# A change to a kernel

A Trainium2 kernel in Tile. Each change is traced through the code before it is run; then its result is given, and at the end why.

## The inputs

From the reference program:

~~~python
D_MODEL = 1024
BATCH = 1
SEQ = 256
DEPTH = 2
N_HEADS = 16
HEAD_DIM = D_MODEL // N_HEADS
CONV_WIDTH = 31
D_FF = ((8 * D_MODEL // 3) + 127) // 128 * 128
N_EXPERTS = 8
TOP_K = 2
Q_BLOCK = 128
EPS = 1e-6
N_A_LAYERS = (DEPTH + 1) // 2
N_B_LAYERS = DEPTH - N_A_LAYERS
N_DENSE = (DEPTH + 1) // 2
N_MOE = DEPTH // 2
FORGET_BIAS_MEAN = 2.0
N_MIXERS = 2
N_POOL_LAYERS = (DEPTH + 1) // 2
N_ATTN_LAYERS = DEPTH // 2
POOL_WINDOWS = (2, 4, 8, 16)
N_POOL_GROUPS = len(POOL_WINDOWS)
POOL_GC = D_MODEL // N_POOL_GROUPS
HEAD_DIM_2 = 64
N_HEADS_2 = D_MODEL // HEAD_DIM_2
N_KV_HEADS = 4
N_GROUPS = N_HEADS_2 // N_KV_HEADS
WINDOW = 128
BLOCK = 128
QKV_DIM = (N_HEADS_2 + 2 * N_KV_HEADS) * HEAD_DIM_2
D_FF_2 = 2816
CONV_W = 3
RMS_EPS = 1e-6
_drawn_inputs = setup_inputs
def setup_inputs(seed=0):
    out = dict(first_inputs(seed))
    for name, value in second_inputs(seed + 1).items():
        if name != "x":
            out[name + "_2"] = value
    return out
def setup_inputs(seed=0):
    import zlib
    import numpy as np
    out = dict(_drawn_inputs(seed))
    spreads = {}
    factors = {'pool_b_2': 2.817, 'attn_b_qkv_2': 4.136, 'ffn_conv_b_2': 3.291}
    for name, (base, spread) in spreads.items():
        noise = np.random.default_rng([zlib.crc32(name.encode()), seed]).standard_normal(out[name].shape)
        drawn = base * np.exp(spread * noise) if base else spread * noise
        out[name] = jnp.asarray(drawn.astype(out[name].dtype))
    for name, factor in factors.items():
        out[name] = (out[name] * factor).astype(out[name].dtype)
    return out
~~~

## The kernel

This version passes the check below. Parts that the changes do not touch are left out, as marked.

~~~python
import numpy as np
import concourse.bass as bass
import concourse.tile as tile
from concourse import mybir
F32 = mybir.dt.float32
F32R = mybir.dt.float32r
I32 = mybir.dt.int32
AF = mybir.ActivationFunctionType
ALU = mybir.AluOpType
AX = mybir.AxisListType
PSUM = bass.MemoryType.PSUM
P = 128
S = 256
D = 1024
NT = D // P
FF = 2816
NP_FF = FF // 256
EPS = 1e-6
NEG = -1.0e30
NE = 8
# ... lines 21 to 27 stand in the diff
CONST_A = [(n, 8) for n in VECS] + [
    ("cbin", 16), ("cwdw", 8 * TAPS), ("cbdw", 8), ("lng", 8), ("lnb", 8), ("cbo", 8),
    ("ident", 128), ("one", 128)]
CONST_B = [("pb", 8), ("psc", 8), ("bq", 8), ("bk", 2), ("bv", 256), ("sink", 16),
           ("fw0", 132), ("fb0", 44), ("fw1", 132), ("fb1", 44), ("bf", 1), ("rb", 8),
           ("wf", 128), ("rw", 64), ("triu", 128), ("strict", 128), ("cmask", 128),
           ("iota", 128), ("dist", 384), ("lt8", 64)]
def offsets(layout):
    off, n = {}, 0
    for name, w in layout:
        off[name] = (n, w)
        n += w
    return off, n
OFF_A, NA = offsets(CONST_A)
OFF_B, NB = offsets(CONST_B)
QPERM = [h for i in range(4) for h in (i, 4 + i)] + [h for i in range(4) for h in (8 + i, 12 + i)]
ATT1 = "q0 q1 s0 v00 v01 t0 s1 p0 q2 v10 t1 s2 p1 v11 q3 o0 t2 s3 p2 o1 o2:0123 t3 o2:45+ p3 o2:67+ o3".split()
ATT2 = "q0 q1 s0 v q2 t0 s1 p0 q3 t1 s2 p1 o0 t2 s3 p2 o1 o2:0123 t3 o2:45+ p3 o2:67+ o3".split()
def unit_plan():
    u = []
    for p in range(4):
        u.append(("conv", "colm", "conv_w_in", 1024 + 256 * p))
        u.append(("conv", "colm", "conv_w_in", 256 * p))
    for p in range(4):
        u.append(("conv", "row", "conv_w_out", 256 * p))
    def ffn(ph, gate, up, g0, u0, down):
        for p in range(NP_FF):
            u.append((ph, "col", gate, g0 + 256 * p))
            u.append((ph, "col", up, u0 + 256 * p))
            if p > 1:
                u.append((ph, "row", down, 256 * (p - 2)))
        for p in (NP_FF - 2, NP_FF - 1):
            u.append((ph, "row", down, 256 * p))
    ffn("ffn", "gate", "up", 0, 0, "down")
    for p in range(4):
        u.append(("att", "col", "w_kvf", 256 * p))
    for what in ATT1:
        if what[0] == "q":
            u.append(("att", "col", "w_q", 256 * int(what[1])))
        elif what[0] == "v":
            u.append(("att", "half", "w_kvf", (4 * int(what[2]), 1024 + 512 * int(what[1]))))
        elif what[0] == "o" and what[-1] != "+":
            u.append(("att", "row", "w_o", 256 * int(what[1])))
    for e in range(NE):
        for c in range(5):
            for w in ("mgate", "mup"):
                for k0 in (0, 4):
                    u.append(("moe", "half", (w, e), (k0, 512 * c)))
            for r in range(2):
                u.append(("moe", "row", ("mdown", e), 512 * c + 256 * r))
        u.append(("moe", "col", ("mgate", e), 2560))
        u.append(("moe", "col", ("mup", e), 2560))
        u.append(("moe", "row", ("mdown", e), 2560))
    u.append(("pool", "pool", "pool", 0))
    ffn("ffa", "in0", "in0", FF, 0, "out0")
    u.append(("at2", "col", "qkv", 1024))
    for what in ATT2:
        if what[0] == "q":
            u.append(("at2", "colq", "qkv", int(what[1])))
        elif what[0] == "v":
            u.append(("at2", "col", "qkv", 1280))
        elif what[0] == "o" and what[-1] != "+":
            u.append(("at2", "rowq", "o2", int(what[1])))
    ffn("ffb", "in1", "in1", FF, 0, "out1")
    return u
PLAN = unit_plan()
def moe_unit(e, c, part):
    return e * EXP_UNITS + 6 * c + part
def moe_order():
    seq = [(e, c) for e in range(NE) for c in range(6)]
    out = []
    for i, (e, c) in enumerate(seq):
        out += [moe_unit(e, c, q) for q in range(4 if c < 5 else 2)]
        if i:
            pe, pc = seq[i - 1]
            out += [moe_unit(pe, pc, q) for q in ((4, 5) if pc < 5 else (2,))]
    pe, pc = seq[-1]
    out += [moe_unit(pe, pc, 2)]
    return out
BAND = -1
def consumption(phases):
    order = []
    base = {}
    for i, (ph, *_r) in enumerate(PLAN):
        base.setdefault(ph, i)
    for ph in ("conv", "ffn", "att", "moe", "pool", "ffa", "at2", "ffb"):
        if ph not in phases:
            continue
        idx = [i for i, r in enumerate(PLAN) if r[0] == ph]
        if ph == "moe":
            order += [base["moe"] + k for k in moe_order()]
        elif ph == "pool":
# ... lines 120 to 123 left out
def pack_weights(I):
    src = {
        "conv_w_in": I["conv_w_in"][0], "conv_w_out": I["conv_w_out"][0],
        "gate": I["ffn_w_gate"][0], "up": I["ffn_w_up"][0], "down": I["ffn_w_down"][0],
# ... lines 128 to 138 left out
    for i, (_ph, kind, name, a) in enumerate(PLAN):
# ... lines 140 to 147 left out
        elif kind == "colm":
            dst.reshape(P, 2, 8, P)[...] = w[:, a:a + 256].reshape(8, P, 2, P).transpose(1, 2, 0, 3)
        elif kind == "colq":
            n = 256 * a
            dst.reshape(P, 8, 256)[...] = w[:, cols[n:n + 256]].reshape(8, P, 256).transpose(1, 0, 2)
        elif kind == "half":
            k0, n0 = a
            dst.reshape(P, 4, 512)[...] = \
                w[k0 * P:(k0 + 4) * P, n0:n0 + 512].reshape(4, P, 512).transpose(1, 0, 2)
        elif kind == "row":
            dst.reshape(P, 2, 1024)[...] = w[a:a + 256].reshape(2, P, 1024).transpose(1, 0, 2)
        elif kind == "rowq":
# ... lines 160 to 185 left out
def pack_consts(I):
# ... lines 187 to 194 left out
    c.update({
# ... lines 196 to 200 left out
        "cwdw": I["conv_w_dw"][0].reshape(TAPS, 8, P).transpose(2, 1, 0).reshape(P, 8 * TAPS),
        "cbdw": vec(I["conv_b_dw"][0]), "lng": vec(I["conv_ln_g"][0]), "lnb": vec(I["conv_ln_b"][0]),
# ... lines 203 to 217 left out
    I = {k: np.asarray(v) for k, v in I.items()}
# ... lines 219 to 221 left out
class Stream:
    def __init__(self, nc, pools, ws, band, order, native):
        self.nc, self.ws, self.band, self.order, self.native = nc, ws, band, order, native
        self.rawp, self.hp, self.lp = pools
        self.raw, self.hi, self.lo = {}, {}, {}
        self.nload = self.nh = self.nl = self.pos = 0
        self.beyond = set()
    def load(self, room=None):
# ... lines 230 to 234 left out
            t = self.rawp.tile([P, 2048], F32, name="raw")
        else:
            self.beyond.add(i)
# ... lines 238 to 241 left out
        self.raw[i] = t
# ... lines 243 to 245 left out
            self.raw[i] = self.rawp.tile([P, 2048], F32, name="raw")
# ... lines 247 to 254 left out
    def h(self, most=9):
        while most and self.nh < min(len(self.order), self.pos + HL_BUFS + 1):
            i = self.nh
            if i not in self.native:
                if i not in self.raw:
                    break
                most -= 1
                self.hi[i] = self.hp.tile([P, 2048], F32R, name="wh")
                self.nc.scalar.activation(out=self.hi[i], in_=self.raw[i], func=AF.Copy)
            self.nh += 1
    def l(self, most=9):
        while most and self.nl < min(self.nh, self.pos + HL_BUFS):
            i = self.nl
            if i not in self.native:
                most -= 1
                t = self.lp.tile([P, 2048], F32R, name="wl")
                self.nc.vector.tensor_tensor(out=t, in0=self.raw.pop(i), in1=self.hi[i].bitcast(F32),
                                             op=ALU.subtract)
# ... lines 273 to 277 left out
        return (self.raw[i], None) if i in self.native else (self.hi[i], self.lo[i])
# ... lines 279 to 296 left out
class Builder:
    def __init__(self, tc, A, phases, dump, ctx):
# ... lines 299 to 302 left out
        self.rawp = ep(tc.tile_pool(name="rawp", bufs=RAW_BUFS))
# ... lines 304 to 306 left out
        self.wk = ep(tc.tile_pool(name="wk", bufs=2))
        self.sm = ep(tc.tile_pool(name="sm", bufs=3))
        self.dram = ep(tc.tile_pool(name="dram", bufs=1, space=bass.MemoryType.DRAM))
        self.ps = ep(tc.tile_pool(name="ps", bufs=4, space=PSUM))
# ... lines 311 to 318 left out
        native = {i for i, o in enumerate(order) if o == BAND or PLAN[o][2] == "conv_w_in"}
        self.st = Stream(nc, (self.rawp, self.hp, self.lp), A["ws"], A["band"], order, native)
# ... lines 321 to 331 left out
    def c(self, name, i=0, n=None):
        if name in OFF_A:
            t, (o, w) = self.ca, OFF_A[name]
        else:
            t, (o, w) = self.cb, OFF_B[name]
        if n is None:
            return t[:, o:o + w]
        return t[:, o + i:o + i + n]
    def big(self, dt, name):
        return self.b8.tile([P, 2048], dt, name=name, tag="b8")
    def bank(self, tag, dt=F32):
        return self.ps.tile([P, 512], dt, name="ps_" + tag, tag=tag)
# ... lines 344 to 349 left out
    def unit_B(self, tag, xs):
        H, L = self.st.cur()
        ps = self.bank(tag)
# ... lines 353 to 362 left out
    def acc_new(self):
        return [self.bank("acc") for _ in range(4)]
    def unit_down(self, acc, acts, first, last, tiles=range(NT)):
        units = [self.st.cur(i) for i in range(len(acts))]
        for j in tiles:
            o = acc[j // 2][:, (j % 2) * S:(j % 2 + 1) * S]
            for i, (xh, xl) in enumerate(acts):
                H, L = units[i]
                for m in range(2):
                    w = slice(m * 1024 + j * P, m * 1024 + j * P + P)
                    a = slice(m * S, (m + 1) * S)
                    self.mm3(o, H[:, w], L[:, w], xh[:, a], xl[:, a],
                             first and i == 0 and m == 0 and j % 2 == 0, last and i == len(acts) - 1 and m == 1)
    def parts(self):
        t = self.wk.tile([P, 1024], F32R, name="parts", tag="y4", bufs=4)
        return t[:, 0:512], t[:, 512:1024]
    def split(self, src, h, l):
        self.nc.scalar.activation(out=h, in_=src, func=AF.Copy)
        self.nc.vector.tensor_tensor(out=l, in0=src, in1=h.bitcast(F32), op=ALU.subtract)
    def rows(self, t, b):
        return t[:, b * 512:(b + 1) * 512]
    def x2(self, b):
        return self.x[:, 2 * b:2 * b + 2, :].rearrange("p a s -> p (a s)")
    def sum_mm(self, ps, col, sq, b, first, last):
        for jj in range(2):
            for t in range(2):
                self.mm(ps[:, col + 2 * t:col + 2 * t + 2],
                        sq[:, jj * S + t * P:jj * S + t * P + P], self.one[:, 0:2],
                        first and b == 0 and jj == 0 and t == 0, last and b == 3 and jj == 1 and t == 1)
    def sums_pe(self, tiles):
        ps = self.bank("g")
# ... lines 394 to 396 left out
    def sums(self, total):
        ps = self.bank("g")
# ... lines 399 to 401 left out
    def plus(self, t, u):
        self.nc.vector.tensor_tensor(out=t, in0=t, in1=u, op=ALU.add)
# ... lines 404 to 410 left out
    def rstd(self, ss):
        v = self.sm.tile([P, 2], F32, name="v")
        self.nc.vector.tensor_scalar(v, ss, 1.0 / D, EPS, op0=ALU.mult, op1=ALU.add)
# ... lines 414 to 416 left out
    def rsqrt(self, v, n=2):
# ... lines 418 to 421 left out
        nc.vector.tensor_scalar(y.bitcast(I32), yi, -1, 0x5F3759DF, op0=ALU.mult, op1=ALU.add)
        for _ in range(3):
# ... lines 424 to 428 left out
            nc.vector.scalar_tensor_tensor(y2, b, 1.5, y, op0=ALU.add, op1=ALU.mult)
            y = y2
        return y
    def bcast(self, r, name="rb", tag="g"):
        return self.bcast_out(self.bcast_mm(r, tag), name)
    def bcast_mm(self, r, tag):
        ps = self.bank(tag)
# ... lines 436 to 438 left out
    def bcast_out(self, ps, name="rb"):
        rb = self.wk.tile([P, S], F32, name=name, tag="rb")
        self.nc.scalar.activation(out=rb, in_=ps[:, :S], func=AF.Copy)
        return rb
    def rb2(self, rb):
        return rb[:, None, :].to_broadcast([P, 2, S])
    def v2(self, t):
        return t.rearrange("p (a s) -> p a s", a=2)
    def square(self, b):
        sq = self.wk.tile([P, 512], F32, name="sq", tag="w1", bufs=4)
        self.nc.scalar.activation(out=sq, in_=self.x2(b), func=AF.Square)
        return sq
    def gained_h(self, b, gain, xs):
        for j in (2 * b, 2 * b + 1):
            self.nc.scalar.activation(out=xs[0][:, j * S:(j + 1) * S], in_=self.x[:, j, :], func=AF.Copy,
                                      scale=self.c(gain, j, 1))
    def gained_l(self, b, gain, xs):
        for j in (2 * b, 2 * b + 1):
            w = slice(j * S, (j + 1) * S)
            self.nc.vector.scalar_tensor_tensor(xs[1][:, w], self.x[:, j, :], self.c(gain, j, 1),
                                                xs[0][:, w].bitcast(F32), op0=ALU.mult, op1=ALU.subtract)
    def added(self, acc, bias=None):
        def upd(b):
            if bias is None:
                self.nc.vector.tensor_tensor(out=self.x2(b), in0=self.x2(b), in1=acc[b], op=ALU.add)
                return
            for j in (2 * b, 2 * b + 1):
                self.nc.vector.scalar_tensor_tensor(
                    self.x[:, j, :], acc[b][:, (j % 2) * S:(j % 2 + 1) * S],
                    self.c(bias, j, 1), self.x[:, j, :], op0=ALU.add, op1=ALU.add)
        return upd
    def residual(self, upd, gain):
        xs = (self.big(F32R, "xh"), self.big(F32R, "xl")) if gain else None
        sqs = []
        for b in range(4):
            if upd is not None:
                upd(b)
            if xs:
                self.gained_h(b, gain, xs)
                if b:
                    self.gained_l(b - 1, gain, xs)
            if b > 1:
                self.plus(sqs[0], sqs[b - 1])
            sqs.append(self.square(b))
        if xs:
            self.gained_l(3, gain, xs)
        total = self.fold(self.plus(sqs[0], sqs[3]))
        if xs:
            self.st.h()
            self.st.l(1)
        return xs, total
    def conv(self):
        nc, st = self.nc, self.st
        W = TAPS - 1 + S
        xg = self.big(F32, "xg")
        self.table(AF.Sigmoid)
        sqs = []
        for b in range(4):
            sqs.append(self.square(b))
            for j in (2 * b, 2 * b + 1):
                nc.vector.tensor_scalar(xg[:, j * S:(j + 1) * S], self.x[:, j, :], self.c("gm0", j, 1), None,
                                        op0=ALU.mult)
            if b:
                self.plus(sqs[0], sqs[b])
        r = self.stats(self.fold(sqs[0]))
        xr = self.big(F32, "xr")
        cc = self.big(F32, "cc")
        def product(ps, unit, m, x):
            for k in range(NT):
                w = m * 1024 + k * P
                self.mm(ps[:, m * S:(m + 1) * S], unit[:, w:w + P], x[:, k * S:(k + 1) * S], k == 0, k == NT - 1)
        def diag(p):
            out = []
            for k0 in range(0, PE_TAPS[p], 8):
                dg = self.big(F32, "dg")
                n = min(8, PE_TAPS[p] - k0)
                for m in range(2):
                    for k in range(n):
                        i = m * n + k
                        nc.scalar.activation(out=dg[:, i * P:(i + 1) * P], in_=self.ident, func=AF.Copy,
                                             scale=self.c("cwdw", (2 * p + m) * TAPS + k0 + k, 1))
# ... lines 520 to 525 stand in the diff
                    for k in range(n):
                        i = m * n + k
                        self.mm(ps[:, m * S:(m + 1) * S], dg[:, i * P:(i + 1) * P],
                                up[:, m * W + k0 + k:m * W + k0 + k + S],
                                k0 + k + m == 0, k0 + k == PE_TAPS[p] - 1)
            return ps
        def out(p, m):
            return cc[:, (2 * p + m) * S:(2 * p + m + 1) * S]
        def glu(p, gps, aps, up, m):
            w = slice(m * S, (m + 1) * S)
            t = self.wk.tile([P, S], F32, name="gs")
            g, a = gps[:, w], aps[:, w]
            if p == 0:
                nc.vector.tensor_tensor(out=t, in0=g, in1=rb, op=ALU.mult)
                a = self.wk.tile([P, S], F32, name="us")
                nc.vector.tensor_tensor(out=a, in0=aps[:, w], in1=rb, op=ALU.mult)
                g = t
# ... lines 543 to 556 stand in the diff
            up = self.wk.tile([P, 2 * W], F32, name="up", tag="w1", bufs=4)
            for m in range(2):
                nc.gpsimd.memset(up[:, m * W:m * W + TAPS - 1], 0.0)
            return up
        def token_sums(ps, col, tile, start, stop):
            for jj in range(2):
                for t in range(2):
                    self.mm(ps[:, col + 2 * t:col + 2 * t + 2], tile[:, jj * S + t * P:jj * S + t * P + P],
                            self.one[:, 0:2], start and jj + t == 0, stop and jj + t == 2)
# ... lines 566 to 572 stand in the diff
        for p in range(4):
            dg = diag(p)
# ... lines 575 to 603 stand in the diff
            st.adv()
            lin = st.cur()[0]
# ... lines 606 to 636 stand in the diff
            token_sums(ss, 4, sq[b], b == 0, False)
# ... lines 638 to 643 stand in the diff
        d = self.sm.tile([P, 2], F32, name="dmu")
        nc.vector.tensor_scalar(d, ss[:, 0:4:2], 1.0 / D, None, op0=ALU.mult)
        v = self.sm.tile([P, 2], F32, name="v")
        nc.vector.tensor_scalar(v, ss[:, 4:8:2], 1.0 / D, EPS, op0=ALU.mult, op1=ALU.add)
        d2 = self.sm.tile([P, 2], F32, name="dmu2")
        nc.vector.scalar_tensor_tensor(d2, d, -1.0, d, op0=ALU.mult, op1=ALU.mult)
        nc.vector.tensor_tensor(out=v, in0=v, in1=d2, op=ALU.add)
        r = self.rsqrt(v)
        rb = self.bcast(r)
        nc.vector.tensor_tensor(out=d, in0=d, in1=r, op=ALU.mult)
        drb = self.bcast(d)
        sh, sl = self.big(F32R, "sh"), self.big(F32R, "sl")
        for b in range(4):
            nc.vector.tensor_tensor(out=self.v2(self.rows(cc, b)), in0=self.v2(self.rows(cc, b)),
                                    in1=self.rb2(rb), op=ALU.mult)
            nc.vector.tensor_tensor(out=self.v2(self.rows(cc, b)), in0=self.v2(self.rows(cc, b)),
                                    in1=self.rb2(drb), op=ALU.subtract)
            for j in (2 * b, 2 * b + 1):
                o = cc[:, j * S:(j + 1) * S]
                nc.scalar.activation(out=o, in_=o, func=AF.Silu, scale=self.c("lng", j, 1),
                                     bias=self.c("lnb", j, 1))
            nc.scalar.activation(out=self.rows(sh, b), in_=self.rows(cc, b), func=AF.Copy)
            if b < 2:
                st.l(1)
            nc.vector.tensor_tensor(out=self.rows(sl, b), in0=self.rows(cc, b),
                                    in1=self.rows(sh, b).bitcast(F32), op=ALU.subtract)
        st.h()
        st.l()
        acc = self.acc_new()
        for p in range(2):
            self.unit_down(acc, [(self.rows(sh, p), self.rows(sl, p))], p == 0, False)
            st.done()
        self.unit_down(acc, [(self.rows(sh, p), self.rows(sl, p)) for p in (2, 3)], False, True)
        st.adv()
        st.adv()
        return acc
    def ffn(self, xs, total, conv=None):
        nc, st = self.nc, self.st
        acc = None
        prev = None
        rb = None
        def scaled(ps, name):
            t = self.wk.tile([P, 512], F32, name=name)
            nc.vector.tensor_tensor(out=self.v2(t), in0=self.v2(ps), in1=self.rb2(rb), op=ALU.mult)
            st.h()
            st.l()
            return t
        def convolved(ps, tile0, name):
            W = S + 2
            up = self.wk.tile([P, 2 * W], F32, name="cu", tag="w1", bufs=4)
            u3 = up.rearrange("p (a w) -> p a w", a=2)
            nc.gpsimd.memset(u3[:, :, 0:2], 0.0)
            nc.vector.tensor_tensor(out=u3[:, :, 2:W], in0=self.v2(ps), in1=self.rb2(rb), op=ALU.mult)
            o = self.wk.tile([P, 512], F32, name=name)
            for m in range(2):
                nc.scalar.activation(out=o[:, m * S:(m + 1) * S], in_=up[:, m * W:m * W + S], func=AF.Identity,
                                     scale=self.c(f"fw{conv}", 3 * (tile0 + m), 1),
                                     bias=self.c(f"fb{conv}", tile0 + m, 1))
            st.h()
            st.l()
            for k in (1, 2):
                for m in range(2):
                    q = o[:, m * S:(m + 1) * S]
                    nc.vector.scalar_tensor_tensor(q, up[:, m * W + k:m * W + k + S],
                                                   self.c(f"fw{conv}", 3 * (tile0 + m) + k, 1), q,
                                                   op0=ALU.mult, op1=ALU.add)
            return o
        def gate_out(p, gps):
            t = scaled(gps, "gs") if conv is None else convolved(gps, 22 + 2 * p, "gs")
            sg = self.wk.tile([P, 512], F32, name="sg")
            nc.scalar.activation(out=sg, in_=t, func=AF.Silu)
            return sg
        pend = []
        for p in range(NP_FF):
            gps = self.unit_B("g", xs)
            st.adv()
            if p:
                sg = gate_out(p, gps)
                ups = self.unit_B("g", xs)
            else:
# ... lines 724 to 726 left out
                rb = self.bcast(r)
                sg = gate_out(p, gps)
            st.adv()
            u = scaled(ups, "us") if conv is None else convolved(ups, 2 * p, "us")
            nc.vector.tensor_tensor(out=u, in0=u, in1=sg, op=ALU.mult)
            ah, al = self.parts()
            nc.scalar.activation(out=ah, in_=u, func=AF.Copy)
            if len(pend) == 2:
                if acc is None:
                    acc = self.acc_new()
                self.unit_down(acc, [pend.pop(0)], p == 2, False)
                st.adv()
                st.h()
            nc.vector.tensor_tensor(out=al, in0=u, in1=ah.bitcast(F32), op=ALU.subtract)
            st.l()
            pend.append((ah, al))
        self.unit_down(acc, pend, False, True)
        st.adv()
        st.adv()
        return acc
    def unit_A(self, ps, xs, t, k0, nk, n, first, last):
        H, L = self.st.cur()
        for k in range(nk):
            a = slice((k0 + k) * S + t * P, (k0 + k) * S + t * P + P)
            w = slice(k * n, (k + 1) * n)
            self.mm3(ps, xs[0][:, a], xs[1][:, a], H[:, w], L[:, w], first and k == 0, last and k == nk - 1)
    def scaled_rows(self, ps, dst, rb):
        self.nc.vector.tensor_tensor(out=self.v2(dst), in0=self.v2(ps), in1=self.rb2(rb), op=ALU.mult)
    def gates_f(self, xs, rb, wfh, wfl):
        nc = self.nc
        ps = self.bank("g")
# ... lines 758 to 761 left out
        z = self.wk.tile([16, S], F32, name="fz", tag="w1", bufs=4)
        nc.vector.tensor_tensor(out=z, in0=ps[:16, :S], in1=rb[:16, :], op=ALU.mult)
        nc.vector.tensor_scalar(z, z, self.c("bf")[:16, :], None, op0=ALU.add)
        e = self.wk.tile([16, S], F32, name="fe", tag="w1", bufs=4)
        nc.scalar.activation(out=e, in_=z, func=AF.Abs)
        nc.scalar.activation(out=e, in_=e, func=AF.Exp, scale=-1.0)
        nc.scalar.activation(out=e, in_=e, func=AF.Ln, bias=1.0)
        nc.vector.scalar_tensor_tensor(z, z, 0.0, e, op0=ALU.min, op1=ALU.subtract)
        return z
    def gates_cum_a(self, lt):
        nc = self.nc
        ps = self.bank("g")
# ... lines 774 to 778 left out
    def gates_cum_b(self, ls):
        nc = self.nc
        tri = self.c("triu")
        ps = self.bank("g")
# ... lines 783 to 789 left out
        pt = self.bank("g")
# ... lines 791 to 793 left out
        ct = self.wk.tile([16, S], F32, name="ct", tag="w1", bufs=4)
# ... lines 795 to 798 left out
    def gates_rows(self, dram, pair):
        t = self.wk.tile([P, 512], F32, name="ck", tag=("us", "sg")[pair % 2])
# ... lines 801 to 803 left out
    def att_scores(self, q, qo, kt, ko, g, begin, sinks=None):
        out, prev = [], None
        for i in range(4):
            half = slice(64 * (i % 2), 64 * (i % 2) + 64)
            ps = self.bank("g")
# ... lines 809 to 817 left out
            out.append(s)
        self.softmax_norm(*prev)
        return out
    def softmax_exp(self, s, nm, sink):
        nc = self.nc
        d = self.sm.tile([P, 2], F32, name="den", bufs=4)
        for t in range(2):
            w = slice(0, P) if t == 0 else slice(P, 384)
            nc.scalar.activation(out=s[:, w], in_=s[:, w], func=AF.Exp, bias=nm[:, t:t + 1],
                                 accum_out=d[:, t:t + 1])
        es = None
        if sink is not None:
            es = self.sm.tile([P, 2], F32, name="es", bufs=4)
            nc.scalar.activation(out=es, in_=nm, func=AF.Exp, bias=sink)
        return d, es
    def softmax_norm(self, s, ds):
        nc = self.nc
        d, es = ds
        if es is not None:
            nc.vector.tensor_tensor(out=d, in0=d, in1=es, op=ALU.add)
# ... lines 838 to 842 left out
    def att_transpose(self, s, pt, tag):
        nc = self.nc
        ps = self.bank(tag)
# ... lines 846 to 848 left out
        nc.scalar.activation(out=pt, in_=ps[:, 0:384], func=AF.Copy)
    def att_values(self, pts, v, vo):
        ps = self.bank("g")
# ... lines 852 to 859 left out
    def att1(self, upd):
        nc, st = self.nc, self.st
# ... lines 862 to 864 left out
        nc.scalar.activation(out=self.identr, in_=self.ident, func=AF.Copy)
        nc.scalar.activation(out=self.cmaskr, in_=self.c("cmask"), func=AF.Copy)
# ... lines 867 to 872 left out
        for p in range(4):
            pss.append(self.unit_B("g", kv))
# ... lines 875 to 879 left out
            if p == 1:
                rb = self.bcast(r)
                self.scaled_rows(pss[0], self.rows(kt, 0), rb)
# ... lines 883 to 886 left out
            self.scaled_rows(pss[p], self.rows(kt, p), rb)
# ... lines 888 to 897 left out
        def v_unit(c, half):
            if half == 0:
                vps[c] = [self.bank("acc") for _ in range(2)]
# ... lines 901 to 903 left out
            if half == 1:
                for t in range(2):
                    nc.scalar.activation(out=v3[:, t, 512 * c:512 * c + 512], in_=vps[c][t], func=AF.Copy,
                                         scale=r[:, t:t + 1])
        def q_unit(g):
            ps = self.unit_B("g", mx)
            st.adv()
            q = self.wk.tile([P, 512], F32, name="gs")
            nc.vector.scalar_tensor_tensor(self.v2(q), self.v2(ps), HEAD_SCALE, self.rb2(rb),
                                           op0=ALU.mult, op1=ALU.mult)
            return q
        def begin(h, ps):
            for c0 in (0, S):
                self.mm(ps[:, c0:c0 + P], self.identr, self.cmaskr, False, True)
            s = self.wk.tile([P, 384], F32, name="s", tag="w1", bufs=4)
# ... lines 919 to 921 left out
            for t in range(2):
                w = slice(0, P) if t == 0 else slice(P, 384)
                nc.vector.scalar_tensor_tensor(s[:, w], ps[:, w], cq[:, 16 * t + h:16 * t + h + 1],
                                               c[:, o:o + P + t * P], op0=ALU.add, op1=ALU.subtract)
# ... lines 926 to 936 left out
    def att_core(self, order, q_unit, v_unit, scores, values):
        st = self.st
        q, ss, pts, os, acc = {}, {}, {}, {}, None
        for n, what in enumerate(order):
# ... lines 941 to 947 left out
            elif what[0] == "v":
# ... lines 949 to 952 left out
            elif what[0] == "s":
                ss[g] = scores(g, q.pop(g))
            elif what[0] == "t":
                pts[g] = []
                for i in range(4):
                    if i % 2 == 0:
                        pair = self.wk.tile([P, 768], F32, name="pt", tag="y4", bufs=4)
                    pt = pair[:, 384 * (i % 2):384 * (i % 2) + 384]
                    self.att_transpose(ss[g][i], pt, "acc" if acc is None else "g")
                    pts[g].append(pt)
# ... lines 963 to 965 left out
            elif what[0] == "p":
                os[g] = self.att_values(pts.pop(g), *values(g))
            else:
                if acc is None:
                    acc = self.acc_new()
                tiles = [int(c) for c in what[3:].rstrip("+")] or range(NT)
                self.unit_down(acc, [os[g]], g == 0, g == 3, tiles)
# ... lines 973 to 978 left out
        return acc
    def router(self, upd, gather_start):
# ... lines 981 to 985 left out
        lps = self.bank("g")
        hps = {}
        sqs = []
        def products(b):
            for j in (2 * b, 2 * b + 1):
# ... lines 991 to 993 left out
                for t in range(2):
                    if j % 4 == 0:
                        hps[t, j // 4] = self.bank("acc" if j else "g")
                    a = slice(j * S + t * P, j * S + t * P + P)
                    nc.tensor.transpose(hps[t, j // 4][:, (j % 4) * P:(j % 4 + 1) * P], xg[:, a], self.ident)
        for b in range(4):
            if upd is not None:
                upd(b)
            sqs.append(self.square(b))
            for j in (2 * b, 2 * b + 1):
                o = xg[:, j * S:(j + 1) * S]
                if j % 2:
                    nc.scalar.activation(out=o, in_=self.x[:, j, :], func=AF.Copy, scale=self.c("gf1", j, 1))
# ... lines 1007 to 1018 left out
        for t in range(2):
            nc.vector.scalar_tensor_tensor(lg[:, 8 * t:8 * t + 8], lps[:, 8 * t:8 * t + 8], r[:, t:t + 1],
                                           self.c("rb"), op0=ALU.mult, op1=ALU.add)
        for q in range(2):
            for t in range(2):
                w = slice(1024 * t + 512 * q, 1024 * t + 512 * q + 512)
                nc.scalar.activation(out=hh[:, w], in_=hps[t, q], func=AF.Copy, scale=r[:, t:t + 1])
        def low():
            for q in range(2):
                for t in range(2):
                    w = slice(1024 * t + 512 * q, 1024 * t + 512 * q + 512)
                    nc.vector.scalar_tensor_tensor(hl[:, w], hps[t, q], r[:, t:t + 1], hh[:, w].bitcast(F32),
                                                   op0=ALU.mult, op1=ALU.subtract)
# ... lines 1032 to 1048 left out
        for t in range(2):
            nc.vector.tensor_tensor(out=c1[t], in0=c1[t], in1=c2[t], op=ALU.add)
        for t in range(2):
            nc.vector.tensor_reduce(out=rank[t], in_=m8(c1[t]), op=ALU.add, axis=AX.X)
        for t in range(2):
            nc.vector.tensor_scalar(sel[:, 8 * t:8 * t + 8], rank[t], 1.5, None, op0=ALU.is_lt)
        pps = self.bank("g")
# ... lines 1056 to 1061 left out
        cps = self.bank("g")
        self.mm(cps[:, 0:8], self.one, sel[:, 0:8], True, False)
        self.mm(cps[:, 0:8], self.one, sel[:, 8:16], False, True)
# ... lines 1065 to 1069 left out
        nc.vector.tensor_copy(out=cnt[:, 0:8], in_=cps[:, 0:8])
        nc.vector.tensor_reduce(out=cnt[:, 8:9], in_=cps[:, 0:8], op=ALU.max, axis=AX.X)
        self.cnt = cnt
        def gates():
            for t in range(2):
# ... lines 1075 to 1078 left out
                nc.scalar.activation(out=ex, in_=l, func=AF.Exp, bias=nm)
# ... lines 1080 to 1086 left out
    def moe(self, upd):
        nc, st = self.nc, self.st
        iota = self.c("iota")
        xg = {}
        def gather_start(p, sel, pos):
            m = self.wk.tile([P, 512], F32R, name="selm", tag="us")
# ... lines 1093 to 1098 left out
        def gather_step(p, b, which=(0, 1)):
            m = xg[p][2]
            for i in which:
                h = (hh, hl)[i]
                ps = self.bank("acc")
# ... lines 1104 to 1108 left out
                nc.scalar.activation(out=self.rows(xg[p][i], b), in_=ps, func=AF.Copy)
        def gates_pos(e):
            sg = self.wk.tile([P, S], F32, name="sgt", tag="w1", bufs=4)
            for t in range(2):
                c = 8 * t + e
                nc.vector.tensor_scalar(sg[:, t * P:(t + 1) * P], iota, pos[:, c:c + 1], gate[:, c:c + 1],
                                        op0=ALU.is_equal, op1=ALU.mult)
            return sg
        def gates_T(sg):
            ps = self.bank("acc")
            for t in range(2):
                nc.tensor.transpose(ps[:, t * P:(t + 1) * P], sg[:, t * P:(t + 1) * P], self.ident)
            o = self.wk.tile([P, S], F32, name="sgT", tag="rb")
            nc.scalar.activation(out=o, in_=ps[:, :S], func=AF.Copy)
            return o
        def scatter_step(y, sgT, b):
            ps = self.bank("acc")
# ... lines 1126 to 1128 left out
            nc.vector.tensor_tensor(out=self.x2(b), in0=self.x2(b), in1=ps, op=ALU.add)
# ... lines 1130 to 1155 left out
        nc.vector.tensor_scalar(self.pos2, pos, -float(P), None, op0=ALU.add)
# ... lines 1157 to 1160 left out
        todo = []
        def down(ah, al, e, c, ahead=True):
            nonlocal yps
            if c == 0:
                yps = [self.bank("acc") for _ in range(2)]
            nm = 4 if c < 5 else 2
            for u in range(nm // 2):
                H, L = st.cur()
                for mm in range(2):
# ... lines 1170 to 1172 left out
                    last = c == 5 and m == nm - 1
                    for q in range(2):
                        w = slice(mm * 1024 + q * 512, mm * 1024 + q * 512 + 512)
                        self.mm3(yps[q], ah[:, a], al[:, a], H[:, w], L[:, w], first, last)
# ... lines 1177 to 1180 left out
            if c == 5:
                y = self.wk.tile([P, 1024], F32, name="y", tag="y4", bufs=4)
                for q in range(2):
                    nc.scalar.activation(out=y[:, 512 * q:512 * q + 512], in_=yps[q], func=AF.Copy)
                todo.append((y, sgT[e]))
        def transposed(a, n):
            ps = self.bank("acc")
# ... lines 1188 to 1193 left out
        for i, (e, c) in enumerate(seq):
            n = 512 if c < 5 else 256
            xh, xl, _m = xg[e // 2]
            gps = self.bank("g")
            unit_rows(gps, xh, xl, e, n, c == 5)
            g = self.wk.tile([P, 512], F32, name="gs")
# ... lines 1200 to 1203 left out
            while todo:
                scatter(*todo.pop())
# ... lines 1206 to 1216 left out
            ups = self.bank("g")
            unit_rows(ups, xh, xl, e, n, c == 5)
            a = self.wk.tile([P, 512], F32, name="sg")
# ... lines 1220 to 1230 left out
        y, w = todo.pop()
        return lambda b: scatter_step(y, w, b)
    def overflow(self, hh, hl, sel, gate, pos):
# ... lines 1234 to 1238 left out
        def expert(e):
            m = self.wk.tile([P, S], F32R, name="selm", tag="us")
            sg = self.wk.tile([P, S], F32, name="sgt", tag="w1", bufs=4)
            for t in range(2):
# ... lines 1243 to 1245 left out
                nc.vector.tensor_scalar(sg[:, t * P:(t + 1) * P], iota, pc, gate[:, bass.ds(e + 8 * t, 1)],
                                        op0=ALU.is_equal, op1=ALU.mult)
            xg = self.wk.tile([P, 1024], F32, name="xg2", tag="y4", bufs=4)
            for q in range(2):
                ps = self.bank("acc")
# ... lines 1251 to 1259 left out
            ps = self.bank("acc")
            for t in range(2):
                nc.tensor.transpose(ps[:, t * P:(t + 1) * P], sg[:, t * P:(t + 1) * P], self.ident)
            sgT = self.wk.tile([P, S], F32, name="sgT", tag="rb")
            nc.vector.tensor_copy(out=sgT, in_=ps[:, :S])
            yps = [self.bank("acc") for _ in range(2)]
# ... lines 1266 to 1270 left out
            for c in range(6):
# ... lines 1272 to 1274 left out
                for which in range(2):
                    ps = self.bank("g")
# ... lines 1277 to 1283 left out
                    res.append(ps)
                g = self.wk.tile([P, 512], F32, name="gs")
                nc.scalar.activation(out=g[:, :n], in_=res[0][:, :n], func=AF.Silu)
                nc.vector.tensor_tensor(out=g[:, :n], in0=res[1][:, :n], in1=g[:, :n], op=ALU.mult)
                ps = self.bank("g")
                for k in range(n // P):
                    nc.tensor.transpose(ps[:, k * P:(k + 1) * P], g[:, k * P:(k + 1) * P], self.ident)
                a = self.wk.tile([P, 512], F32, name="sg")
# ... lines 1292 to 1299 left out
            y = self.wk.tile([P, 1024], F32, name="y", tag="y4", bufs=4)
            for q in range(2):
                nc.vector.tensor_copy(out=y[:, 512 * q:512 * q + 512], in_=yps[q])
            for b in range(4):
                ps = self.bank("g")
# ... lines 1305 to 1307 left out
                nc.vector.tensor_tensor(out=self.x2(b), in0=self.x2(b), in1=ps, op=ALU.add)
# ... lines 1309 to 1323 left out
    def pool(self, upd0):
        nc, st = self.nc, self.st
# ... lines 1326 to 1330 left out
        ss = self.bank("acc")
# ... lines 1332 to 1338 left out
        def mixed(b):
            ps = self.bank("g")
# ... lines 1341 to 1345 left out
            zps.append(ps)
        st.h(1)
        for b in range(4):
# ... lines 1349 to 1352 left out
            sqs.append(self.square(b))
            for j in (2 * b, 2 * b + 1):
                w, g = slice(j * S, (j + 1) * S), self.gg[:, j:j + 1]
                nc.scalar.activation(out=xh[:, w], in_=self.x[:, j, :], func=AF.Copy, scale=g)
                nc.vector.scalar_tensor_tensor(xl[:, w], self.x[:, j, :], g, xh[:, w].bitcast(F32),
                                               op0=ALU.mult, op1=ALU.subtract)
            for j in (2 * b, 2 * b + 1):
                nc.scalar.activation(out=self.x[:, j, :], in_=self.x[:, j, :], func=AF.Copy,
                                     scale=self.c("gfin", j, 1))
# ... lines 1362 to 1367 left out
        nc.vector.tensor_scalar(v[:, 0:2], ss[:, 0:4:2], 1.0 / D, EPS, op0=ALU.mult, op1=ALU.add)
        nc.vector.tensor_scalar(v[:, 2:4], ss[:, 1:4:2], 1.0 / D, None, op0=ALU.mult)
        nc.vector.scalar_tensor_tensor(v[:, 2:4], v[:, 0:2], EPS, v[:, 2:4], op0=ALU.mult, op1=ALU.add)
# ... lines 1371 to 1374 left out
        rps = self.bcast_mm(r, "acc")
        for b in range(4):
            for t in range(2):
# ... lines 1378 to 1380 left out
                else:
                    nc.scalar.activation(out=o, in_=i, func=AF.Copy, scale=r[:, 2 + t:3 + t])
            ps = self.bank("acc")
# ... lines 1384 to 1388 left out
            outs.append(ps)
# ... lines 1390 to 1393 left out
        def normed(b):
            nc.vector.tensor_tensor(out=self.x[:, 2 * b:2 * b + 2, :], in0=self.x[:, 2 * b:2 * b + 2, :],
                                    in1=self.rb2(rb1), op=ALU.mult)
            for m in range(2):
                j = 2 * b + m
                nc.scalar.activation(out=self.x[:, j, :], in_=self.x[:, j, :], func=AF.Identity,
                                     bias=self.pbs[:, j:j + 1])
        def upd(b):
            for m in range(2):
                j = 2 * b + m
                nc.vector.scalar_tensor_tensor(self.x[:, j, :], outs[b][:, m * S:(m + 1) * S],
                                               self.c("psc", j, 1), self.x[:, j, :], op0=ALU.mult, op1=ALU.add)
# ... lines 1406 to 1410 left out
    def att2(self, upd):
        nc, st = self.nc, self.st
# ... lines 1413 to 1418 left out
        ps = self.unit_B("g", xs)
# ... lines 1420 to 1423 left out
        def bcast():
            rb.append(self.bcast(r))
            self.scaled_rows(ps, kt[:, 0:512], rb[0])
            for m in range(2):
                o = kt[:, m * S:(m + 1) * S]
                nc.scalar.activation(out=o, in_=o, func=AF.Identity, bias=self.c("bk", m, 1))
        def v_unit():
            ps = self.bank("g")
# ... lines 1432 to 1434 left out
            for t in range(2):
                nc.vector.scalar_tensor_tensor(v3[:, t, :], ps[:, t * S:(t + 1) * S], r[:, t:t + 1], self.c("bv"),
                                               op0=ALU.mult, op1=ALU.add)
        def q_unit(u):
            ps = self.unit_B("g", xs)
            if u == 0:
                bcast()
            st.adv()
            q = self.wk.tile([P, 512], F32, name="gs")
            self.scaled_rows(ps, q, rb[0])
            for m in range(2):
                o = q[:, m * S:(m + 1) * S]
                nc.scalar.activation(out=o, in_=o, func=AF.Identity, bias=bq8[:, 2 * u + m:2 * u + m + 1],
                                     scale=HEAD_SCALE)
# ... lines 1449 to 1451 left out
        def begin(i, ps):
            h = QPERM[i]
            slope = 2.0 ** (-8.0 / 16 * (h + 1))
            s = self.wk.tile([P, 384], F32, name="s", tag="w1", bufs=4)
            nc.vector.scalar_tensor_tensor(s, dist, -slope, ps[:, 0:384], op0=ALU.mult, op1=ALU.add)
# ... lines 1457 to 1466 left out
    def final(self, upd):
        nc = self.nc
        _, sqs = self.residual(upd, None)
        rb = self.bcast(self.stats(sqs))
        for b in range(4):
            o = self.wk.tile([P, 512], F32, name="us")
# ... lines 1473 to 1478 left out
        st, ph = self.st, self.phases
# ... lines 1480 to 1505 left out
def kernel(**inputs):
# ... lines 1507 to 1518 left out
    return np.ascontiguousarray(y.transpose(2, 1, 0)).reshape(1, S, D)
~~~

## The check

Each version is built for the chip and then run in the instruction-level simulator with its race detector on. The run must end, and the outputs must be finite and agree with the reference within bounds. A version can fail by a data race, a semaphore race, a deadlock, NaN or inf, wrong values, a read of memory that it has not written, or a refusal by the build. The simulator fills memory that was never written with NaN and refuses most reads of bytes that still belong to an earlier tile. Tile gives a tile its slot at its first write; tiles of one tag take their slots in the order in which the code first writes them, while other ready work may be reordered; a deadlock over slots is found when the kernel is built.

## Change 1, to the kernel above

~~~diff
--- before.py
+++ after.py
@@ -21,7 +21,8 @@
 EXP_UNITS = 33
 TAPS = 31
 HEAD_SCALE = 0.125
-PE_TAPS = (8, 8, 8, 14)
+PE_TAPS = (0, 3, 4, 9)
+ACT_TAPS = (7, 12, 12, 12)
 RAW_BUFS = 5
 HL_BUFS = 3
 VECS = ["gm0", "gf0", "gkv", "gm1", "gf1", "gfin", "hm0", "hf0", "hm1", "hf1", "hfin"]
@@ -520,6 +521,8 @@
                 out.append((dg, k0, n))
             return out
         def taps_pe(p, dgs, up):
+            if not dgs:
+                return None
             ps = self.bank("acc")
             for dg, k0, n in dgs:
                 for m in range(2):
@@ -543,14 +546,27 @@
             nc.scalar.activation(out=t, in_=g, func=AF.Sigmoid, bias=self.c("cbin", 8 + 2 * p + m, 1))
             nc.vector.scalar_tensor_tensor(up[:, m * W + TAPS - 1:(m + 1) * W], a, self.c("cbin", 2 * p + m, 1), t,
                                            op0=ALU.add, op1=ALU.mult)
-        def tap_last(p, up, m):
-            k = TAPS - 1
-            nc.scalar.activation(out=out(p, m), in_=up[:, m * W + k:m * W + k + S], func=AF.Identity,
-                                 scale=self.c("cwdw", (2 * p + m) * TAPS + k, 1), bias=self.c("cbdw", 2 * p + m, 1))
-        def tap(p, up, m, k):
-            nc.vector.scalar_tensor_tensor(out(p, m), up[:, m * W + k:m * W + k + S],
-                                           self.c("cwdw", (2 * p + m) * TAPS + k, 1), out(p, m),
-                                           op0=ALU.mult, op1=ALU.add)
+        def taps_act(p, up):
+            for i in range(ACT_TAPS[p]):
+                k = PE_TAPS[p] + i
+                d = self.rows(cc, p) if i == 0 else self.wk.tile([P, 512], F32, name="pr", tag=("sg", "us")[i % 2])
+                for m in range(2):
+                    w = self.c("cwdw", (2 * p + m) * TAPS + k, 1)
+                    o, u = d[:, m * S:(m + 1) * S], up[:, m * W + k:m * W + k + S]
+                    if i == 0:
+                        nc.scalar.activation(out=o, in_=u, func=AF.Identity, scale=w,
+                                             bias=self.c("cbdw", 2 * p + m, 1))
+                    else:
+                        nc.scalar.activation(out=o, in_=u, func=AF.Copy, scale=w)
+                if i:
+                    nc.gpsimd.tensor_tensor(out=self.rows(cc, p), in0=self.rows(cc, p), in1=d, op=ALU.add)
+        def tap(p, acc, up, m, k):
+            o, u = acc[:, m * S:(m + 1) * S], up[:, m * W + k:m * W + k + S]
+            w = self.c("cwdw", (2 * p + m) * TAPS + k, 1)
+            if k == PE_TAPS[p] + ACT_TAPS[p]:
+                nc.vector.tensor_scalar(o, u, w, None, op0=ALU.mult)
+            else:
+                nc.vector.scalar_tensor_tensor(o, u, w, o, op0=ALU.mult, op1=ALU.add)
         def taps_add(p, ps):
             nc.vector.tensor_tensor(out=self.rows(cc, p), in0=self.rows(cc, p), in1=ps, op=ALU.add)
         def padded():
@@ -566,7 +582,7 @@
         sq = {}
         def centred(b):
             nc.vector.tensor_tensor(out=self.v2(self.rows(cc, b)), in0=self.v2(self.rows(cc, b)),
-                                    in1=self.rb2(mub), op=ALU.subtract)
+                                    in1=self.rb2(mub[0]), op=ALU.subtract)
             sq[b] = self.wk.tile([P, 512], F32, name="csq", tag="y4", bufs=4)
             nc.scalar.activation(out=sq[b], in_=self.rows(cc, b), func=AF.Square)
         prev = None
@@ -575,29 +591,31 @@
             gps, aps = self.bank("g"), self.bank("g")
             gate = st.cur()[0]
             up = padded()
+            k0 = PE_TAPS[p] + ACT_TAPS[p]
             if p == 0:
                 lin = st.cur(1)[0]
                 product(gps, gate, 0, xg)
                 rb = self.bcast(r)
                 product(aps, lin, 0, xg)
                 glu(p, gps, aps, up, 0)
-                tap_last(p, up, 0)
                 for b in range(4):
                     nc.vector.tensor_tensor(out=self.v2(self.rows(xr, b)), in0=self.v2(self.rows(xg, b)),
                                             in1=self.rb2(rb), op=ALU.mult)
-                for k in range(PE_TAPS[0], PE_TAPS[0] + 12):
-                    tap(p, up, 0, k)
+                dacc = self.bank("acc")
+                for k in range(k0, k0 + 12):
+                    tap(p, dacc, up, 0, k)
                 product(gps, gate, 1, xg)
                 st.adv()
                 product(aps, lin, 1, xg)
                 st.adv()
                 glu(p, gps, aps, up, 1)
-                tap_last(p, up, 1)
-                for k in range(PE_TAPS[0], TAPS - 1):
-                    if k + 12 < TAPS - 1:
-                        tap(p, up, 0, k + 12)
-                    tap(p, up, 1, k)
+                taps_act(p, up)
+                for k in range(k0, TAPS):
+                    if k + 12 < TAPS:
+                        tap(p, dacc, up, 0, k + 12)
+                    tap(p, dacc, up, 1, k)
                 prev = (p, dg, up)
+                pacc = dacc
                 continue
             for m in range(2):
                 product(gps, gate, m, xr)
@@ -606,31 +624,37 @@
             for m in range(2):
                 product(aps, lin, m, xr)
             st.adv()
-            if p == 3:
-                mps = self.bank("acc")
-                for b in range(2):
-                    token_sums(mps, 0, self.rows(cc, b), b == 0, b == 1)
             for m in range(2):
                 glu(p, gps, aps, up, m)
             cps = taps_pe(*prev)
             prev = (p, dg, up)
-            for m in range(2):
-                tap_last(p, up, m)
-            st.h()
-            if p == 3:
+            last, pacc = pacc, self.bank("acc")
+            taps_act(p, up)
+            todo = {}
+            if p == 1:
+                todo[2] = lambda: taps_add(0, last)
+            elif p == 2:
+                st.h()
+                todo[3] = lambda: taps_add(1, last)
+                todo[5] = lambda: taps_add(1, cps)
+            else:
+                mps = self.bank("g")
+                for b in range(2):
+                    token_sums(mps, 0, self.rows(cc, b), b == 0, b == 1)
                 mean = self.sm.tile([P, 2], F32, name="mu")
-                nc.vector.tensor_scalar(mean, mps[:, 0:4:2], 2.0 / D, None, op0=ALU.mult)
-                mub = self.bcast(mean, "mub")
+                todo[1] = lambda: nc.vector.tensor_scalar(mean, mps[:, 0:4:2], 2.0 / D, None, op0=ALU.mult)
+                todo[2] = lambda: taps_add(2, cps)
+                todo[4] = lambda: taps_add(2, last)
+                mub = []
+                todo[3] = lambda: mub.append(self.bcast(mean, "mub"))
+                for b, i in ((0, 5), (1, 6), (2, 8)):
+                    todo[i] = lambda b=b: centred(b)
                 lps = taps_pe(*prev)
-            for k in range(PE_TAPS[p], TAPS - 1):
+            for i, k in enumerate(range(k0, TAPS)):
                 for m in range(2):
-                    tap(p, up, m, k)
-                if k == TAPS - 8:
-                    taps_add(p - 1, cps)
-                    if p == 3:
-                        centred(2)
-                if p == 3 and k in (TAPS - 12, TAPS - 10):
-                    centred((k - TAPS + 12) // 2)
+                    tap(p, pacc, up, m, k)
+                if i in todo:
+                    todo[i]()
         self.table(AF.Silu)
         ss = self.bank("acc")
         for b in range(2):
@@ -638,6 +662,7 @@
         token_sums(ss, 0, self.rows(cc, 2), False, False)
         token_sums(ss, 4, sq[2], False, False)
         taps_add(3, lps)
+        taps_add(3, pacc)
         centred(3)
         token_sums(ss, 0, self.rows(cc, 3), False, True)
         token_sums(ss, 4, sq[3], False, True)
~~~

### Trace

1. The diff, in order.
 - Constants: `PE_TAPS` becomes (0, 3, 4, 9), and `ACT_TAPS` (7, 12, 12, 12) is new.
 - `taps_pe` returns None for an empty list.
 - `tap_last` goes. `taps_act` writes `cc` rows on ScalarE, writes "pr" tiles under tags "sg"/"us", and adds them on GpSimd.
 - `tap` now accumulates into a passed tile, a PSUM bank of tag "acc".
 - `centred` reads `mub[0]`.
 - p = 0 takes `dacc`, with tap bounds from `k0`.
 - p > 0 takes `pacc`, keeps `last`, moves `mps` to tag "g", calls `st.h()` only at p = 2, and schedules work through `todo`.
 - The tail adds `taps_add(3, pacc)`.

2. Is every tap counted once?
 - p = 0: PE none, ScalarE 0..6, VectorE 7..30.
 - p = 1: PE 0..2, ScalarE 3..14, VectorE 15..30.
 - p = 2: PE 0..3, ScalarE 4..15, VectorE 16..30.
 - p = 3: PE 0..8, ScalarE 9..20, VectorE 21..30.
 - The sums are 31 each. The bias enters only at `if i == 0`.
 - At p = 0 the m = 0 half runs 7..18 first. Then `k + 12 < TAPS` lets k = 7..18 supply 19..30, while m = 1 runs 7..30. Coverage is complete.

3. Is the accumulator ever read unwritten? `k == PE_TAPS[p] + ACT_TAPS[p]` selects `tensor_scalar`, which writes the half outright. It is the first call for each m: k = 7 for both halves at p = 0, then 15, 16 and 21. Later calls read what that one wrote.

4. Operand legality.
 - `scalar_tensor_tensor(o, u, w, o)` has `u` and `w` in SBUF and `o` in PSUM. The Trainium skill's PSUM page allows one PSUM tensor input to VectorE and 4-byte writes; here there is one, in fp32.
 - The GpSimd add has `cc`, `d` and output all in SBUF, so the bar on GpSimd reaching PSUM is not touched.
 - The ScalarE calls use a per-partition scale: with Copy, as `diag` does, for i > 0, and with Identity and a bias, as `tap_last` did, for i == 0.

5. `diag` and `taps_pe`.
 - p = 0: `range(0, 0, 8)` gives []. At p = 1 `cps` is None, and the p = 1 `todo` holds only `taps_add(0, last)`, so None is never an operand.
 - p = 3: blocks (0, 8) and (8, 1). The second gives i = m, uses dg columns 0..255, and stops at 8 == 8.
 - The start flag falls only at k0 + k + m == 0. That clears the whole bank's bits, so m = 1 overwrites at k = 0 and then adds.
 - dg tiles number 0, 1, 1, 2 against 1, 1, 1, 2 before. Demand on "b8" falls by one, and the p = 3 peak (xr, cc, one old dg, two new) is unchanged.

6. "acc" has four banks. In order of first write:
 - `dacc` takes s0, the p = 1 `pacc` s1, the p = 2 `cps` s2, the p = 2 `pacc` s3.
 - p = 3 `cps` needs a fifth place. s0 is freed by `taps_add(0, last)` at p = 1, i = 2.
 - `lps` is written before p = 3's `pacc`, because `taps_pe(*prev)` precedes the tap loop. s1 is freed at p = 2, i = 3, and s2 at i = 5, so both are served.
 - `ss` takes s3, freed by `taps_add(2, last)` at p = 3, i = 4.
 - `acc_new` needs four: `cps` is freed at p = 3, i = 2, `lps` and `pacc` by the two tail adds, and `ss` by the statistics before `acc_new`.
 - Each release stands earlier in VectorE's stream than the work that depends on the claimant. No cycle appears.

7. "g" banks. At p = 3 `mps` follows `gps` and `aps`. The `gps` and `aps` banks from earlier trips were freed by their `glu` reads, and `mps` is freed by the mean at i = 1 before `bcast` at i = 3. At most four are needed.

8. Does `todo` run in full? Trips number 16, 15 and 10 for p = 1, 2, 3; the largest keys are 2, 5 and 8. At p = 3 the mean comes at i = 1, `mub` at 3, and `centred` at 5, 6, 8. Row 2 receives `cps` at 2 and `last` at 4, before `centred(2)`. The lambdas run within their own trip, and `b=b` binds the index.

9. Are rows 0 and 1 complete when `mps` sums them? Row 0 has its GpSimd adds and the p = 1 VectorE add; it has no PE part. Row 1 gets `last` and `cps` at p = 2. Both precede `token_sums` in the code, and Tile orders the accesses. The factor 2.0/D for half the channels remains. Row 3 gets `lps` and `pacc` before `centred(3)`.

10. "pr" slots. Tags "us" and "sg" alternate with two buffers each. At p = 0 `glu` leaves two "us" tiles, which VectorE consumes in the same `glu`; pr 1 and 3 reuse them. Pr i waits for the GpSimd add of pr i - 4, which needs only earlier ScalarE output. Both tags already carry [P, 512] fp32 tiles, so no space is added.

11. GpSimd after GpSimd: the skill warns that consecutive Pool instructions are not a barrier between cores. The chain updates row `p` over the same 128 partitions each time, so each core reads what it wrote itself, and Tile tracks the dependency. The `padded` memsets use a different tile; "w1" has four buffers for four `up` tiles, and the `square` tiles finish first.

12. Dropped `st.h()` calls.
 - At p = 1, pos is 4, so only native units up to index 7 could pass; nothing is lost.
 - At p = 2, pos 6 allows indices 8 and 9. If their raw tiles are missing, `break` leaves them for later.
 - At p = 3 the old call could reach 10 and 11. The unchanged `st.h()` before `unit_down` has the same bound at pos 8.
 - The `st.l(1)` calls at b = 0 and 1 need only 8 and 9.
 - The bodies of `adv` and `done` are left out. The printed bounds give the same state entering the output product.

13. Weighing. No fault was followed to a failure. The riskiest new access is VectorE's read-modify-write in PSUM banks rotated with PE groups. It closes with the first-tap `tensor_scalar` and with the `taps_add` calls that release each bank before its next claimant. The forecast is a pass, with residual doubt in the hidden stream code and slot scheduling.

Verdict before the run: it passes the check (chance of passing: 86 in 100).

### Result

The version passed the check.

## Why change 1 passed

A near version deadlocked:

~~~text
DeadlockException: Deadlock detected!
Tile raw_844 (needed by I-845, InstDMACopy from kernel.py::242) is waiting for a slot of tag 'raw' (without tag= or offset=, a tile's tag is its name) of pool 'rawp' (bufs=5); all of that tag's slots are held by raw_340, raw_459, raw_477, raw_616, raw_634.
Tile ps_acc_651 (needed by I-727, InstTensorScalarPtr from kernel.py::565) is waiting for a slot of tag 'acc' of pool 'ps' (bufs=4); all of that tag's slots are held by ps_acc_492, ps_acc_642, ps_acc_698, ps_acc_708.
If the tiles on a line above must be live at the same time, raise bufs= for their tag or give some of them another tag.
  line 1538, in kernel: with _tile.TileContext(nc) as tc:
~~~

From that version to this one:

~~~diff
--- before.py
+++ after.py
@@ -522,4 +522,6 @@
             return out
         def taps_pe(p, dgs, up):
+            if not dgs:
+                return None
             ps = self.bank("acc")
             for dg, k0, n in dgs:
@@ -637,9 +639,8 @@
                 todo[5] = lambda: taps_add(1, cps)
             else:
-                mps = self.bank("acc")
+                mps = self.bank("g")
                 for b in range(2):
                     token_sums(mps, 0, self.rows(cc, b), b == 0, b == 1)
                 mean = self.sm.tile([P, 2], F32, name="mu")
-                lps = taps_pe(*prev)
                 todo[1] = lambda: nc.vector.tensor_scalar(mean, mps[:, 0:4:2], 2.0 / D, None, op0=ALU.mult)
                 todo[2] = lambda: taps_add(2, cps)
@@ -649,4 +650,5 @@
                 for b, i in ((0, 5), (1, 6), (2, 8)):
                     todo[i] = lambda b=b: centred(b)
+                lps = taps_pe(*prev)
             for i, k in enumerate(range(k0, TAPS)):
                 for m in range(2):
~~~

The tightest place is the first write of p = 3's `pacc`, the `tensor_scalar` in `tap`. Three other "acc" banks are live there: `last` (read by `taps_add(2, last)` at i = 4), `cps` (read at i = 2) and `lps` (read after the loop). With `pacc` that makes four, exactly `bufs=4`. The line that keeps it so is `mps = self.bank("g")`.

The near version had `mps` in "acc", read only at i = 1, so five banks were needed at once. The message fits by counting ids. After `ps_acc_642` come 8 matmuls (four taps, two halves), then `ps_acc_651`. `taps_act` then gives 24 activations, 11 tiles and 11 adds, leading to `ps_acc_698`. Eight `token_sums` matmuls and `mean` lead to `ps_acc_708`, and 18 matmuls lead to I-727. So 642 is `cps`, 651 `pacc`, 698 `mps` and 708 `lps`; 492 is likely `last`. The first tap waits for a bank whose release comes later in the same tap loop. The `raw_844` wait is likely a consequence.

The deciding rule is a slot from first write until the tile's last use is done (here a read), with each engine held to its written order by `ep(tc.manual_schedule())`; the first write comes from the check's statement, and the message shows the four banks held. Moving `lps` past lambda definitions emits nothing new, and the guard drops a bank that was never written.

On a chip. No chip run of this version is shown, and a pass in the simulator leaves that open.

The trace in hindsight. Step 6 decided it, with step 7: it counts the "acc" banks through p = 3 with `mps` out of them, and step 7 gives `mps` a "g" bank freed at i = 1. One detail is not settled by the printed code. Step 6 says "`ss` takes s3, freed by `taps_add(2, last)` at p = 3, i = 4". In its own numbering `cps` holds s0, and `taps_add(2, cps)` frees that at i = 2, so two slots are free by then and either may serve `ss`. The conclusion stands. The tap sums (31 each), the `todo` keys and the "pr" reuse at i - 4 recount correctly. Step 12 rested on the left-out bodies of `adv` and `done`; the pass settles that doubt and the slot doubt for the simulator and the build.

To carry over. When a change keeps an accumulator in a PSUM tag across a loop, count the banks of that tag live at its first write, including those whose last read is scheduled inside that loop.
